# Start-up reordering: the identity load on the sync queue under its own semaphore, input transposes before the gain vectors, and the lower-bound softmax moved after the first split

A Trainium2 kernel in raw Bass, reviewed for correctness before it was run.

## The reference

~~~python
import math
import jax, jax.numpy as jnp
from jax import lax
import numpy as np
D_MODEL = 1024
BATCH = 1
SEQ = 512
DEPTH = 1
ATT_HEADS = 8
ATT_KV_HEADS = 2
ATT_HEAD_DIM = 64
ROT_DIM = ATT_HEAD_DIM // 4
ROPE_THETA = 500000.0
WINDOW = 128
ATT_BLOCK = 128
HG_HEADS = 4
HG_DIM = 128
HG_CHUNK = 64
ATT_WIDTH = ATT_HEADS * ATT_HEAD_DIM
KV_WIDTH = ATT_KV_HEADS * ATT_HEAD_DIM
HG_WIDTH = HG_HEADS * HG_DIM
MIX_WIDTH = ATT_WIDTH + HG_WIDTH
IN_SIZES = (ATT_WIDTH, KV_WIDTH, KV_WIDTH, HG_WIDTH, HG_WIDTH, HG_WIDTH, HG_WIDTH, HG_WIDTH)
IN_WIDTH = ATT_WIDTH + 2 * KV_WIDTH + 5 * HG_WIDTH
D_FF = 2816
FFN_RES_WEIGHT = 0.5
EPS = 1e-6
NEG_INF = -1e30
kernel_name = "hymba_swa_hgrn2_macaron_encoder"
def rmsnorm(x, w):
    xf = x.astype(jnp.float32)
    y = xf * lax.rsqrt(jnp.mean(xf * xf, axis=-1, keepdims=True) + EPS)
    return (y * w.astype(jnp.float32)).astype(x.dtype)
def swiglu(x, w_gate, w_up, w_down):
    return (jax.nn.silu(x @ w_gate) * (x @ w_up)) @ w_down
def partial_rope(t, pos):
    half = ROT_DIM // 2
    inv_freq = jnp.exp(-math.log(ROPE_THETA) * jnp.arange(half, dtype=jnp.float32) * 2.0 / ROT_DIM)
    ang = pos[:, None] * inv_freq[None, :]
    cos = jnp.cos(ang)[None, :, None, :]
    sin = jnp.sin(ang)[None, :, None, :]
    tf = t.astype(jnp.float32)
    t1, t2, rest = tf[..., :half], tf[..., half:ROT_DIM], tf[..., ROT_DIM:]
    return jnp.concatenate([t1 * cos - t2 * sin, t2 * cos + t1 * sin, rest], axis=-1).astype(t.dtype)
def windowed_gqa_sink(q, k, v, sink):
    B, S = q.shape[0], q.shape[1]
    nb = S // ATT_BLOCK
    G = ATT_HEADS // ATT_KV_HEADS
    qb = q.reshape(B, nb, ATT_BLOCK, ATT_KV_HEADS, G, ATT_HEAD_DIM)
    pad = ((0, 0), (ATT_BLOCK, ATT_BLOCK), (0, 0), (0, 0))
    kp = jnp.pad(k, pad).reshape(B, nb + 2, ATT_BLOCK, ATT_KV_HEADS, ATT_HEAD_DIM)
    vp = jnp.pad(v, pad).reshape(B, nb + 2, ATT_BLOCK, ATT_KV_HEADS, ATT_HEAD_DIM)
    def band(t):
        return jnp.concatenate([t[:, :-2], t[:, 1:-1], t[:, 2:]], axis=2)
    kb, vb = band(kp), band(vp)
    blk = jnp.arange(nb)
    q_pos = blk[:, None, None] * ATT_BLOCK + jnp.arange(ATT_BLOCK)[None, :, None]
    k_pos = blk[:, None, None] * ATT_BLOCK - ATT_BLOCK + jnp.arange(3 * ATT_BLOCK)[None, None, :]
    valid = (k_pos >= 0) & (k_pos < S) & (jnp.abs(k_pos - q_pos) <= WINDOW)
    sink_f = sink.astype(jnp.float32).reshape(ATT_KV_HEADS, G)[None, :, :, None, None]
    scale = ATT_HEAD_DIM ** -0.5
    def one_block(args):
        qn, kn, vn, mn = args
        s = jnp.einsum('bqhgd,bkhd->bhgqk', qn, kn).astype(jnp.float32) * scale
        s = jnp.where(mn, s, NEG_INF)
        m = jnp.maximum(jnp.max(s, axis=-1, keepdims=True), sink_f)
        p = jnp.exp(s - m)
        p = p / (jnp.sum(p, axis=-1, keepdims=True) + jnp.exp(sink_f - m))
        return jnp.einsum('bhgqk,bkhd->bqhgd', p.astype(vn.dtype), vn)
    o = lax.map(one_block, (jnp.moveaxis(qb, 1, 0), jnp.moveaxis(kb, 1, 0), jnp.moveaxis(vb, 1, 0), valid))
    return jnp.moveaxis(o, 0, 1).reshape(B, S, ATT_WIDTH)
def gla_chunk_scan(q, k, v, log_f):
    B, S, H, DK = q.shape
    DV = v.shape[-1]
    n = S // HG_CHUNK
    def chunks(t):
        return t.reshape(B, n, HG_CHUNK, H, t.shape[-1]).transpose(1, 0, 3, 2, 4)
    mask = jnp.tril(jnp.ones((HG_CHUNK, HG_CHUNK), dtype=bool))[:, :, None]
    def step(state, xs):
        qc, kc, vc, gc = xs
        b = jnp.cumsum(gc, axis=2)
        decay = jnp.exp(jnp.where(mask, b[:, :, :, None, :] - b[:, :, None, :, :], NEG_INF))
        scores = jnp.einsum('bhtsk,bhsk->bhts', qc[:, :, :, None, :] * decay, kc)
        o = (jnp.einsum('bhts,bhsv->bhtv', scores, vc)
             + jnp.einsum('bhtk,bhkv->bhtv', qc * jnp.exp(b), state))
        b_last = b[:, :, -1:, :]
        state = (state * jnp.exp(b_last)[:, :, 0, :, None]
                 + jnp.einsum('bhsk,bhsv->bhkv', kc * jnp.exp(b_last - b), vc))
        return state, o
    state0 = jnp.zeros((B, H, DK, DV), jnp.float32)
    _, o = lax.scan(step, state0, (chunks(q), chunks(k), chunks(v), chunks(log_f)))
    return o.transpose(1, 0, 3, 2, 4).reshape(B, S, H, DV)
def hgrn2_direction(q, v, f_logit, lb):
    f = lb + (1.0 - lb) * jax.nn.sigmoid(f_logit)
    return gla_chunk_scan(q, 1.0 - f, v, jnp.log(f))
def layer_lower_bound(lb_raw, layer):
    return jnp.cumsum(jax.nn.softmax(lb_raw.astype(jnp.float32), axis=0), axis=0)[layer]
def hybrid_mixer(u, w_in, attn_sink, attn_out_norm, lb_fwd, lb_bwd, hg_out_norm, w_out, layer):
    B, S, _ = u.shape
    proj = u @ w_in
    cuts, acc = [], 0
    for size in IN_SIZES[:-1]:
        acc += size
        cuts.append(acc)
    q, k, v, hq, hf_fwd, hf_bwd, hi, hg = jnp.split(proj, cuts, axis=-1)
    pos = jnp.arange(S, dtype=jnp.float32)
    q = partial_rope(q.reshape(B, S, ATT_HEADS, ATT_HEAD_DIM), pos)
    k = partial_rope(k.reshape(B, S, ATT_KV_HEADS, ATT_HEAD_DIM), pos)
    v = v.reshape(B, S, ATT_KV_HEADS, ATT_HEAD_DIM)
    att = rmsnorm(windowed_gqa_sink(q, k, v, attn_sink), attn_out_norm)
    heads = lambda t: t.reshape(B, S, HG_HEADS, HG_DIM).astype(jnp.float32)
    qh = jax.nn.sigmoid(heads(hq))
    vh = jax.nn.silu(heads(hi))
    lbf = layer_lower_bound(lb_fwd, layer).reshape(HG_HEADS, HG_DIM)
    lbb = layer_lower_bound(lb_bwd, layer).reshape(HG_HEADS, HG_DIM)
    o_fwd = hgrn2_direction(qh, vh, heads(hf_fwd), lbf)
    flip = lambda t: jnp.flip(t, axis=1)
    o_bwd = flip(hgrn2_direction(flip(qh), flip(vh), flip(heads(hf_bwd)), lbb))
    o = rmsnorm(o_fwd + o_bwd, hg_out_norm) * jax.nn.silu(heads(hg))
    hgo = o.reshape(B, S, HG_WIDTH).astype(u.dtype)
    return jnp.concatenate([att, hgo], axis=-1) @ w_out
def setup_inputs(seed: int = 0) -> dict:
    key = jax.random.key(seed)
    ks = jax.random.split(key, 24)
    f32 = jnp.float32
    def w(k, shape, fan_in):
        return jax.random.normal(k, shape, f32) * (fan_in ** -0.5)
    def gain(k, shape):
        return 1.0 + 0.02 * jax.random.normal(k, shape, f32)
    return {
        "x": jax.random.normal(ks[0], (BATCH, SEQ, D_MODEL), f32),
        "ffn1_pre_norm": gain(ks[1], (DEPTH, D_MODEL)),
        "ffn1_post_norm": gain(ks[2], (DEPTH, D_MODEL)),
        "ffn1_w_gate": w(ks[3], (DEPTH, D_MODEL, D_FF), D_MODEL),
        "ffn1_w_up": w(ks[4], (DEPTH, D_MODEL, D_FF), D_MODEL),
        "ffn1_w_down": w(ks[5], (DEPTH, D_FF, D_MODEL), D_FF),
        "mix_pre_norm": gain(ks[6], (DEPTH, D_MODEL)),
        "mix_post_norm": gain(ks[7], (DEPTH, D_MODEL)),
        "w_in": w(ks[8], (DEPTH, D_MODEL, IN_WIDTH), D_MODEL),
        "attn_sink": 0.5 * jax.random.normal(ks[9], (DEPTH, ATT_HEADS), f32),
        "attn_out_norm": gain(ks[10], (DEPTH, ATT_WIDTH)),
        "hgrn_lb_fwd": 0.1 * jax.random.normal(ks[11], (DEPTH + 1, HG_WIDTH), f32),
        "hgrn_lb_bwd": 0.1 * jax.random.normal(ks[12], (DEPTH + 1, HG_WIDTH), f32),
        "hgrn_out_norm": gain(ks[13], (DEPTH, HG_DIM)),
        "w_out": w(ks[14], (DEPTH, MIX_WIDTH, D_MODEL), MIX_WIDTH),
        "ffn2_pre_norm": gain(ks[15], (DEPTH, D_MODEL)),
        "ffn2_post_norm": gain(ks[16], (DEPTH, D_MODEL)),
        "ffn2_w_gate": w(ks[17], (DEPTH, D_MODEL, D_FF), D_MODEL),
        "ffn2_w_up": w(ks[18], (DEPTH, D_MODEL, D_FF), D_MODEL),
        "ffn2_w_down": w(ks[19], (DEPTH, D_FF, D_MODEL), D_FF),
    }
def reference(x, ffn1_pre_norm, ffn1_post_norm, ffn1_w_gate, ffn1_w_up, ffn1_w_down,
              mix_pre_norm, mix_post_norm, w_in, attn_sink, attn_out_norm,
              hgrn_lb_fwd, hgrn_lb_bwd, hgrn_out_norm, w_out,
              ffn2_pre_norm, ffn2_post_norm, ffn2_w_gate, ffn2_w_up, ffn2_w_down):
    for l in range(DEPTH):
        h = swiglu(rmsnorm(x, ffn1_pre_norm[l]), ffn1_w_gate[l], ffn1_w_up[l], ffn1_w_down[l])
        x = x + FFN_RES_WEIGHT * rmsnorm(h, ffn1_post_norm[l])
        h = hybrid_mixer(rmsnorm(x, mix_pre_norm[l]), w_in[l], attn_sink[l], attn_out_norm[l],
                         hgrn_lb_fwd, hgrn_lb_bwd, hgrn_out_norm[l], w_out[l], l)
        x = x + rmsnorm(h, mix_post_norm[l])
        h = swiglu(rmsnorm(x, ffn2_pre_norm[l]), ffn2_w_gate[l], ffn2_w_up[l], ffn2_w_down[l])
        x = x + FFN_RES_WEIGHT * rmsnorm(h, ffn2_post_norm[l])
    return x
_drawn_inputs = setup_inputs
def setup_inputs(seed=0):
    import zlib
    import numpy as np
    out = dict(_drawn_inputs(seed))
    spreads = {}
    factors = {'ffn1_pre_norm': 3.014,
     'ffn1_post_norm': 4.543,
     'mix_post_norm': 11.357,
     'attn_sink': 8.0,
     'attn_out_norm': 55.595,
     'hgrn_lb_fwd': 153.344,
     'hgrn_lb_bwd': 32.487,
     'hgrn_out_norm': 95.633,
     'ffn2_pre_norm': 19.771,
     'ffn2_post_norm': 121.066}
    for name, (base, spread) in spreads.items():
        noise = np.random.default_rng([zlib.crc32(name.encode()), seed]).standard_normal(out[name].shape)
        drawn = base * np.exp(spread * noise) if base else spread * noise
        out[name] = __import__('jax').numpy.asarray(drawn.astype(out[name].dtype))
    for name, factor in factors.items():
        out[name] = (out[name] * factor).astype(out[name].dtype)
    return out
~~~

## The kernel before

This version passed the check below.

Parts that the change does not touch are left out, as marked.

~~~python
import numpy as np
import concourse.bass as bass
from concourse import mybir
from contextlib import ExitStack
P = 128
TOK = 512
D = 1024
F = 2816
KD = D // P
KF = F // P
TT = TOK // P
HQ, HKV, DH = 8, 2, 64
G = HQ // HKV
NH = 4
ROT = 16
THETA = 500000.0
WINDOW = 128
EPS = 1e-6
SCALE = DH ** -0.5
NSLOT = 4
KSPLIT = ((0, 8), (8, 7), (15, 7))
BIG = 8e30
SLOT = KD * P
C_Q, C_K, C_V = 0, 512, 640
C_HQ, C_HFF, C_HFB, C_HI, C_HG = 768, 1280, 1792, 2304, 2816
N_UP = 2 * KF
N_DOWN = len(KSPLIT) * KD
FFN1 = 0
MIX = N_UP + N_DOWN
MIX_UNITS = 26
OUT = MIX + MIX_UNITS
# ... lines 32 to 62 left out
def host_tables():
# ... lines 64 to 91 left out
    return {
        "t_square": np.ascontiguousarray(np.concatenate([ident, swap, band], 1)),
        "t_rope": np.ascontiguousarray(np.concatenate([cos, sin], 1)),
        "t_mask": np.ascontiguousarray(np.stack(levels, 1)),
    }
def encoder_layer(nc, io, out):
    fp32, f32r, u8 = mybir.dt.float32, mybir.dt.float32r, mybir.dt.uint8
    ALU, ACT, AX = mybir.AluOpType, mybir.ActivationFunctionType, mybir.AxisListType
    ctx = ExitStack()
    with ctx:
        def sb(name, shape, dt=fp32, to=ctx):
            return to.enter_context(nc.sbuf_tensor(name, shape, dt))
        def sem(name):
            return ctx.enter_context(nc.semaphore(name))
        xT = sb("xT", [P, KD, TOK])
        raw = sb("raw", [P, NSLOT, SLOT])
        WH, WL = sb("WH", [P, NSLOT, SLOT], f32r), sb("WL", [P, NSLOT, SLOT], f32r)
        NV = 6 * KD + 4 * NH + 4
        vec_rows = sb("vec_rows", [NV, P])
        vecs = sb("vecs", [P, NV])
        gains = vecs[:, 0:6 * KD].rearrange("p (v k) -> p v k", k=KD)
        lbr = vecs[:, 6 * KD:6 * KD + 4 * NH].rearrange("p (d r h) -> p d r h", d=2, r=2)
        attgain = vecs[:, 6 * KD + 4 * NH:NV]
        sink = sb("sink", [P, HQ])
        HGN = sb("HGN", [P, P])
        small = sb("small", [P, 256])
        ident = sb("ident", [P, P])
        ones, eps = sb("ones", [P, 1]), sb("eps", [P, 1])
        rt_root, rt = sb("rt_root", [P, 6, TT]), sb("rt", [P, 6, TT])
        RSB = sb("RSB", [P, TOK])
        TMP = sb("TMP", [P, 2, TOK])
        SQ = sb("SQ", [P, 2, TOK])
        SQX = sb("SQX", [P, 2, TOK])
        SS, SSX = sb("SS", [P, TOK]), sb("SSX", [P, TOK])
        XH = sb("XH", [P, KD, TOK], f32r)
        with nc.sbuf_tensor("YB", [P, KD, TOK], fp32) as YB:
            pass
        XL = sb("XL", [P, KD, TOK], f32r)
        ps = [ctx.enter_context(nc.psum_tensor(f"ps{b}", [P, 512], fp32)) for b in range(8)]
        STAT, BC = ps[6], ps[7]
        turn = (ps[4], ps[5], ps[7])
        def place(*wanted):
            with ExitStack() as region:
                return [region.enter_context(nc.sbuf_tensor(n, s, d)) for n, s, d in wanted]
# ... lines 136 to 145 left out
        *_, HGATE, ATT, S, PT = place(
            *[(n + "_", s, d) for n, s, d in common], ("HGATE", [P, TT, TOK], fp32), ("ATT", [P, TT, TOK], fp32),
            ("S", [P, 2, HQ, 3 * P], fp32), ("PT", [P, 2, 3 * P], fp32))
        mask_in, = place(("mask_in", [P, 7, TOK], fp32))
        YM, = place(("YM", [P, KD, TOK], fp32))
        lbm, lbs = small[:, 0:8], small[:, 8:16]
        lb, lb1 = small[:, 16:24], small[:, 24:32]
        m8, nm8, l8, e8, r8 = ([small[:, 48 + 16 * n + 8 * b:56 + 16 * n + 8 * b] for b in range(2)] for n in range(5))
        oss, oroot, orr = (small[:, 128 + 16 * n:144 + 16 * n] for n in range(3))
        ass, aroot, arr = (small[:, 176 + 4 * n:180 + 4 * n] for n in range(3))
        MIX_ORDER = [4, 5, 6, 7, 0, 1, 2, 3]
        OUT_BANK = [ps[b] for b in (2, 3, 4, 5, 0, 1, 0, 1)]
        BACK = [[ps[b] for b in (0, 1, 2, 3)], [ps[b] for b in (4, 5, 6, 0)]]
        raw_full = [sem(f"raw_full{s}") for s in range(NSLOT)]
        hi_done, lo_done = sem("hi_done"), sem("lo_done")
        unit_used = sem("unit_used")
        second_full = [sem(f"second_full{j}") for j in range(G)]
        const_in, mix_in, x_in = sem("const_in"), sem("mix_in"), [sem(f"x_in{c}") for c in range(TT)]
        CONST_IN, MIX_IN = 12 * 16, 4 * 16
        set_up = sem("set_up")
        lo_first = sem("lo_first")
        x_turned = sem("x_turned")
        x_ready, xh_ready, xl_ready = sem("x_ready"), sem("xh_ready"), sem("xl_ready")
        x_squared, x_summed = sem("x_squared"), sem("x_summed")
        y_copied, y_squared, y_summed = sem("y_copied"), sem("y_squared"), sem("y_summed")
        stat_ready, root_ready, rt_ready, bc_ready, rsb_ready = (
            sem(n) for n in ("stat_ready", "root_ready", "rt_ready", "bc_ready", "rsb_ready"))
        gate_scaled, up_scaled, gate_sig, h_ready = (sem(n) for n in ("gate_scaled", "up_scaled", "gate_sig", "h_ready"))
        vchain, achain, pchain = sem("vchain"), sem("achain"), sem("pchain")
        proj_taken, proj_sig = sem("proj_taken"), sem("proj_sig")
        base_ready, tree_ready = sem("base_ready"), sem("tree_ready")
        scores_ready, scores_masked, scores_copied = sem("scores_ready"), sem("scores_masked"), sem("scores_copied")
        pv_done, o_copied = sem("pv_done"), sem("o_copied")
        rot_ready, rope_done, va_turned, va_ready = (sem(n) for n in ("rot_ready", "rope_done", "va_turned", "va_ready"))
        s_ready, s_max, s_exp, s_soft = (sem(n) for n in ("s_ready", "s_max", "s_exp", "s_soft"))
        s_norm = sem("s_norm")
        pt_ready, pt_even, pt_odd, att_pv_done, att_copied = (
            sem(n) for n in ("pt_ready", "pt_even", "pt_odd", "att_pv_done", "att_copied"))
        nm_ready, att_sq, osq, oroot_ready, mix_turned, mixh, mixl = (
            sem(n) for n in ("nm_ready", "att_sq", "osq", "oroot_ready", "mix_turned", "mixh", "mixl"))
        att_sum, att_stat, aroot_ready, arr_ready, att_bc, att_tmp = (
            sem(n) for n in ("att_sum", "att_stat", "aroot_ready", "arr_ready", "att_bc", "att_tmp"))
        orr_ready, hg_final = sem("orr_ready"), sem("hg_final")
        wide_sig, vecs_turned = sem("wide_sig"), sem("vecs_turned")
        out_turned, out_copied, out_copied_v, stored = (sem(n) for n in ("out_turned", "out_copied", "out_copied_v", "stored"))
        lb_max, lb_exp = sem("lb_max"), sem("lb_exp")
        w_of = {s: (io[f"ffn{s}_w_gate"][0].rearrange("(k p) f -> p k f", p=P),
                    io[f"ffn{s}_w_up"][0].rearrange("(k p) f -> p k f", p=P),
                    io[f"ffn{s}_w_down"][0].rearrange("(k p) f -> p k f", p=P)) for s in (1, 2)}
        w_in = io["w_in"][0].rearrange("(k p) f -> p k f", p=P)
        w_out = io["w_out"][0].rearrange("(k p) f -> p k f", p=P)
        MIXU, SCHEDULE = mixer_units(), mixer_schedule()
        NARROW = [n for n, u in enumerate(MIXU) if u[0] not in ("hi", "hg")]
        TURNED = [n for n, u in enumerate(MIXU) if u[0] in ("k", "q")]
        HEADED = [n for n, u in enumerate(MIXU) if u[0] == "head"]
# ... lines 201 to 209 left out
        ALL_TAKEN = len(NARROW) + TT
# ... lines 211 to 214 left out
        def _(sp):
            def load(n, quarter, src):
                if n >= NSLOT:
                    sp.wait_ge(lo_done, quarter * NSLOT + (n - NSLOT + 1))
                nk = src.shape[1]
                dst = raw[:, n % NSLOT, 0:nk * src.shape[2]].rearrange("p (k f) -> p k f", k=nk)
                sp.dma_start(dst, src).then_inc(raw_full[n % NSLOT], 16)
            def load_pair(n, j):
                sp.wait_ge(lo_done, n - NSLOT + 1)
                dst = raw[:, n % NSLOT, :].rearrange("p (k s d) -> p s k d", k=KD, s=HKV)
                for s, full in enumerate((raw_full[n % NSLOT], second_full[j])):
                    c = C_Q + (s * G + j) * DH
                    sp.dma_start(dst[:, s], w_in[:, :, c:c + DH]).then_inc(full, 16)
            def load_ffn(s, first):
                gate, up, down = w_of[s]
                for b in range(NSLOT):
                    load(first + b, 0, (gate, up)[b % 2][:, :, (b // 2) * P:(b // 2 + 1) * P])
                with sp.Fori(0, KF // 2 - 1) as i:
                    for b in range(NSLOT):
                        load(first + NSLOT + b, i, (gate, up)[b % 2][:, :, bass.ds(i * (2 * P) + (2 + b // 2) * P, P)])
                for m in range(KD):
                    for u, (k0, nk) in enumerate(KSPLIT):
                        load(first + N_UP + len(KSPLIT) * m + u, 0, down[:, k0:k0 + nk, m * P:(m + 1) * P])
            for c in range(TT):
                sp.dma_start(xin[:, c, :], io["x"][0, c * P:(c + 1) * P, :]).then_inc(x_in[c], 16)
            load_ffn(1, FFN1)
            for u, unit in enumerate(MIXU):
                if u == NSLOT:
                    sp.wait_ge(unit_used, MIX)
                    sp.dma_start(mask_in[:, :, :], io["t_mask"]).then_inc(mix_in, 16)
                    sp.dma_start(rope[:, :, :], io["t_rope"].rearrange("p (a t) -> p a t", a=2)).then_inc(mix_in, 16)
                    sp.dma_start(swap[:, :], io["t_square"][:, P:2 * P]).then_inc(mix_in, 16)
                    sp.dma_start(band[:, :], io["t_square"][:, 2 * P:5 * P]).then_inc(mix_in, 16)
                if unit[0] == "q":
                    load_pair(MIX + u, unit[1])
                elif unit[0] in ("hi", "hg"):
                    c = C_HI if unit[0] == "hi" else C_HG
                    load(MIX + u, 0, w_in[:, unit[1]:unit[1] + 2, c:c + 4 * P])
                else:
                    c = (C_HQ, C_HFF, C_HFB)[unit[2]] + unit[1] * P if unit[0] == "head" else {"k": C_K, "v": C_V}[unit[0]]
                    load(MIX + u, 0, w_in[:, :, c:c + P])
            for m in range(KD):
                load(OUT + m, 0, w_out[:, :, m * P:(m + 1) * P])
            load_ffn(2, FFN2)
            for half, c, copied, count in ((0, 0, out_copied, 1), (0, 1, out_copied, 2), (0, 2, out_copied, 3), (0, 3, out_copied, 4),
                                           (1, 0, out_copied_v, 1), (1, 1, out_copied, 5), (1, 2, out_copied_v, 2), (1, 3, out_copied, 6)):
                sp.wait_ge(copied, count)
                f = slice(half * 512, (half + 1) * 512)
                sp.dma_start(out[0, c * P:(c + 1) * P, f], xout[:, c, f]).then_inc(stored, 16)
            sp.wait_ge(stored, 8 * 16)
        @block.gpsimd
        def _(pool):
            def lo(n, quarter, size):
                pool.wait_ge(hi_done, quarter * NSLOT + (n + 1))
                s = n % NSLOT
                if n == 2:
                    pool.wait_ge(lo_first, 2)
                pool.tensor_tensor(WL[:, s, 0:size], raw[:, s, 0:size], WH[:, s, 0:size].bitcast(fp32),
                                   ALU.subtract).then_inc(lo_done, 3 if n == 2 else 1)
            def sum_x(e):
                if e:
# ... lines 276 to 316 left out
        def _(act):
            def hi(n, quarter=0, size=SLOT):
# ... lines 319 to 323 left out
                s = n % NSLOT
                nc.scalar.activation(WH[:, s, 0:size], raw[:, s, 0:size], ACT.Copy).then_inc(hi_done, 1)
            def unit_size(n):
                for f in (FFN1, FFN2):
# ... lines 328 to 335 left out
            def root(s):
                act.wait_ge(stat_ready, s + 1)
                nc.scalar.activation(rt_root[:, s, :], STAT[:, 0:TT], ACT.Sqrt, bias=eps[:, :], scale=1.0 / D).then_inc(root_ready, 1)
            def preload(func):
                nc.scalar.activation(small[:, 33:34], eps[:, :], func)
            def split_high(e, k):
                act.wait_ge(x_ready, KD * e + k + 1)
                if e < 3:
                    if not k and e:
                        act.wait_ge(unit_used, (FFN1 + N_UP + N_DOWN, OUT + KD)[e - 1])
                    nc.scalar.activation(XH[:, k, :], xT[:, k, :], ACT.Copy, scale=gains[:, 2 * e, k:k + 1]).then_inc(xh_ready, 1)
                    if k >= 2:
                        act.wait_ge(x_summed, KD * e + k - 1)
                    nc.scalar.activation(SQX[:, k % 2, :], xT[:, k, :], ACT.Square).then_inc(x_squared, 1)
            def square_y(m, count, buf):
                act.wait_ge(y_copied, count + m + 3)
                if m >= 2 or count:
                    act.wait_ge(y_summed, count + m - 1)
                nc.scalar.activation(SQ[:, m % 2, :], buf[:, m, :], ACT.Square).then_inc(y_squared, 1)
            def ffn(f, first):
                for k in range(KD):
                    split_high(2 * f, k)
                root(4 * f)
                preload(ACT.Sigmoid)
                def sig(j, a):
                    act.wait_ge(gate_scaled, j)
                    nc.scalar.activation(SQX[:, a, :], TMP[:, a, :], ACT.Sigmoid).then_inc(gate_sig, 1)
                with act.Fori(0, KF // 2 - 1) as i:
                    for a in range(2):
                        for b in range(2):
                            hi(first + NSLOT + 2 * a + b, i)
                        sig(i * 2 + (KF * f + a + 1), a)
                done[0] = first + N_UP
                for a in range(2):
                    ahead(first + N_UP + 2 * a + 1)
                    sig(KF * f + KF - 2 + a + 1, a)
                preload(ACT.Sqrt)
                for m in range(KD):
                    ahead(first + N_UP + 3 * m + 6)
                    square_y(m, 16 * f, YB)
            act.dma_start(ident[:, :], io["t_square"][:, 0:P]).then_inc(const_in, 16)
            row = 0
            for name in ("ffn1_pre_norm", "ffn1_post_norm", "mix_pre_norm", "mix_post_norm", "ffn2_pre_norm", "ffn2_post_norm"):
                act.dma_start(vec_rows[row:row + KD, :], io[name][0].rearrange("(k p) -> k p", p=P)).then_inc(const_in, 16)
                row += KD
            for name in ("hgrn_lb_fwd", "hgrn_lb_bwd"):
                act.dma_start(vec_rows[row:row + 2 * NH, :], io[name].rearrange("r (h p) -> (r h) p", p=P)).then_inc(const_in, 16)
                row += 2 * NH
            act.dma_start(vec_rows[row:row + 4, :], io["attn_out_norm"][0].rearrange("(k p) -> k p", p=P)).then_inc(const_in, 16)
            act.dma_start(sink[:, :], io["attn_sink"][0].partition_broadcast(P)).then_inc(const_in, 16)
            act.dma_start(HGN[:, :], io["hgrn_out_norm"][0].partition_broadcast(P)).then_inc(const_in, 16)
            act.wait_ge(lb_max, 1)
            nc.scalar.activation(lbr, lbr, ACT.Exp).then_inc(lb_exp, 1)
            ahead(3)
            act.wait_ge(set_up, 1)
            ffn(0, FFN1)
            root(1)
            for k in range(KD):
                split_high(1, k)
            root(2)
            preload(ACT.Sigmoid)
            nsig = [0]
            def wide_sigmoid(used, before):
                act.wait_ge(unit_used, used)
                for c in range(TT):
                    if c >= 2:
                        act.wait_ge(proj_taken, before + c - 1)
                    nc.scalar.activation(SQX[:, c % 2, :], ps[c][:, :], ACT.Sigmoid, scale=rt[:, 2, c:c + 1]).then_inc(wide_sig, 1)
            def head_sigmoid(n):
                h, t = MIXU[n][1:]
                act.wait_ge(proj_taken, taken(n))
# ... lines 407 to 435 left out
            act.wait_ge(osq, TT)
            nc.scalar.activation(oroot, oss, ACT.Sqrt, bias=eps[:, :], scale=1.0 / P).then_inc(oroot_ready, 1)
            preload(ACT.Exp)
            ahead(OUT + 2)
            def split_mix(i):
# ... lines 441 to 447 left out
            for b in range(TT + 1):
                if b < TT:
                    act.wait_ge(nm_ready, b + 1)
                for n in range(HQ):
                    if b > 1 and n == 3:
                        split_mix(b - 2)
                    if b < TT:
                        nk = 3 if 0 < b < TT - 1 else 2
                        w = S[:, b % 2, n, 0:nk * P]
                        nc.scalar.activation(w, w, ACT.Exp, bias=nm8[b % 2][:, n:n + 1], scale=SCALE,
                                             accum_out=l8[b % 2][:, n:n + 1]).then_inc(s_exp, 1)
                        if n == HQ - 1:
                            nc.scalar.activation(e8[b % 2], e8[b % 2], ACT.Exp).then_inc(s_soft, 1)
                    if b and n % 2:
                        c = b - 1
# ... lines 463 to 480 left out
            act.wait_ge(att_stat, 1)
            nc.scalar.activation(aroot, STAT[:, TT:2 * TT], ACT.Sqrt, bias=eps[:, :], scale=1.0 / (HQ * DH)).then_inc(aroot_ready, 1)
            for i in range(4, KD):
                split_mix(i)
# ... lines 485 to 490 left out
            for half, c in ((0, 0), (0, 1), (0, 2), (0, 3), (1, 1), (1, 3)):
                act.wait_ge(out_turned, half + 1)
                nc.scalar.activation(xout[:, c, half * 512:(half + 1) * 512], BACK[half][c][:, :], ACT.Copy).then_inc(out_copied, 1)
        @block.tensor
        def _(pe):
            def three(dst, s, k, xh, xl, first, last):
                w = slice(k * P, (k + 1) * P)
                nc.tensor.matmul(dst, WH[:, s, w], xh, start=first, stop=False)
                nc.tensor.matmul(dst, WH[:, s, w], xl, start=False, stop=False)
                return nc.tensor.matmul(dst, WL[:, s, w], xh, start=False, stop=last)
            def abreast(first, banks, e):
                for k in range(KD):
                    pe.wait_ge(xl_ready, KD * e + k + 1)
                    pe.wait_ge(xh_ready, KD * e + k + 1)
                    if k == KD - (1 if e else 2):
                        stat(2 * e, SSX, x_summed, KD * e + KD)
                    if k == KD - 1 and not e:
                        spread(0)
                    for u, bank in enumerate(banks):
                        if not k and first + u < 2:
                            pe.wait_ge(lo_first, first + u + 1)
                        elif not k:
                            pe.wait_ge(lo_done, first + u + 1)
                        mm = three(bank[:, :], (first + u) % NSLOT, k, XH[:, k, :], XL[:, k, :], not k, k == KD - 1)
                        if k == KD - 1:
                            mm.then_inc(unit_used, 1)
                if e:
                    spread(2 * e)
            def stat(s, sums, ready, count):
                pe.wait_ge(ready, count)
                for c in range(TT):
                    mm = nc.tensor.matmul(STAT[:, c:c + 1], sums[:, c * P:(c + 1) * P], ones[:, :], start=True, stop=True)
                mm.then_inc(stat_ready, 1)
            def spread(s):
                pe.wait_ge(rt_ready, s + 1)
                for c in range(TT):
                    mm = nc.tensor.matmul(BC[:, c * P:(c + 1) * P], rt[:, s, c:c + 1].broadcast_to([P, P]), ident[:, :],
                                          start=True, stop=True)
                mm.then_inc(bc_ready, 1)
            def half(n, bank, p):
                if not p:
                    pe.wait_ge(lo_done, n + 1)
                for k in range(KD // 2 * p, KD // 2 * (p + 1)):
                    mm = three(bank[:, :], n % NSLOT, k, XH[:, k, :], XL[:, k, :], not k, k == KD - 1)
                if p:
                    mm.then_inc(unit_used, 1)
            def whole(n, quarter, bank, xh, xl, k0=0, nk=KD, first=True, last=True):
                pe.wait_ge(lo_done, quarter * NSLOT + (n + 1))
                for k in range(nk):
                    mm = three(bank[:, :], n % NSLOT, k, xh[:, k0 + k, :], xl[:, k0 + k, :],
                               first and not k, last and k == nk - 1)
                mm.then_inc(unit_used, 1)
            def ffn(f, first):
                abreast(first, ps[0:4], 2 * f)
                with pe.Fori(0, KF // 2 - 1) as i:
                    for a in range(2):
                        pe.wait_ge(up_scaled, i * 2 + (KF * f + a + 1))
                        for b in range(2):
                            whole(first + NSLOT + 2 * a + b, i, ps[2 * a + b], XH, XL)
                hh, hl = hid[f]
                with pe.Fori(0, 2) as i:
                    for m in range(4):
                        for u, (k0, nk) in enumerate(KSPLIT):
                            if m == 0:
                                pe.wait_ge(h_ready, KF * f + min(k0 + nk, KF))
                            if not u:
                                pe.wait_ge(y_copied, i * 4 + (16 * f + m + 1))
                            whole(first + N_UP + 3 * m + u, i * 3, ps[4 + m % 2], hh, hl, k0, nk, not u, u == 2)
                stat(4 * f + 1, SS, y_summed, 16 * f + KD)
                spread(4 * f + 1)
            pe.wait_ge(const_in, CONST_IN)
            nc.tensor.transpose(ps[6][:, 0:NV], vec_rows[:, :], ident[0:NV, 0:NV]).then_inc(vecs_turned, 1)
            for k in range(KD):
                if k >= 3:
                    pe.wait_ge(x_ready, k - 2)
                for c in range(TT):
                    if not k:
                        pe.wait_ge(x_in[c], 16)
                    mm = nc.tensor.transpose(turn[k % 3][:, c * P:(c + 1) * P], xin[:, c, k * P:(k + 1) * P], ident[:, :])
                mm.then_inc(x_turned, 1)
            ffn(0, FFN1)
            def wide(n, k0, cs):
                s = n % NSLOT
                for c in cs:
                    for kk in range(2):
                        k, w, t = k0 + kk, slice(kk * 512, (kk + 1) * 512), slice(c * P, (c + 1) * P)
                        nc.tensor.matmul(ps[c][:, :], XH[:, k, t], WH[:, s, w], start=not k, stop=False)
                        nc.tensor.matmul(ps[c][:, :], XL[:, k, t], WH[:, s, w], start=False, stop=False)
                        mm = nc.tensor.matmul(ps[c][:, :], XH[:, k, t], WL[:, s, w], start=False, stop=k == KD - 1)
                if TT - 1 in cs:
                    mm.then_inc(unit_used, 1)
            def level_side(h, lv, side):
# ... lines 583 to 585 left out
            def scores(h, g):
# ... lines 587 to 598 left out
                if g == 0:
                    for c in range(TT):
                        t = slice(c * P, (c + 1) * P)
                        mm = nc.tensor.matmul(to[:, t], KS[:, b, t], Qh[:, b, t], start=True, stop=True)
                elif g < 8:
                    for side in range(2):
                        q = level_side(h, g - 1, side)
                        for c in range(TT):
                            mm = nc.tensor.matmul(to[:, side * 256 + c * 64:side * 256 + (c + 1) * 64],
                                                  W[:, b, 2 if side else 1, c * P:(c + 1) * P], q[:, c], start=True, stop=True)
                elif g == 8:
                    for c in range(TT):
                        o = c ^ 1
                        fwd = o > c
                        mm = nc.tensor.matmul(to[:, c * P:(c + 1) * P], W[:, b, 2 if fwd else 1, c * P:(c + 1) * P],
                                              W[:, b, 0 if fwd else 3, o * P:(o + 1) * P], start=True, stop=True)
                else:
                    back = g - 9
                    o = 256 * (1 - back)
                    for c in range(2):
                        ck = 2 * back + c
                        mm = nc.tensor.matmul(to[:, c * 256:(c + 1) * 256], W[:, b, 1 if back else 2, ck * P:(ck + 1) * P],
                                              W[:, b, 3 if back else 0, o:o + 256], start=True, stop=True)
                mm.then_inc(scores_ready, 1)
            def values(h):
# ... lines 624 to 632 left out
                for t in range(TT):
                    for n, c in enumerate(range(TT)):
# ... lines 635 to 638 left out
                        else:
                            at = (c % 2) * 256 + (t % 2) * P
                            s = SX[:, 1 + c // 2, at:at + P]
                        mm = nc.tensor.matmul(BC[:, t * P:(t + 1) * P], s, V[:, c, h * P:(h + 1) * P],
                                              start=not n, stop=n == TT - 1)
                mm.then_inc(pv_done, 1)
            def turn_unit(n):
# ... lines 646 to 652 left out
                else:
                    r = TURNED.index(n)
                    pe.wait_ge(mix_in, MIX_IN)
                    if r:
                        pe.wait_ge(rope_done, r)
                    nc.tensor.matmul(ps[6][:, :], swap[:, :], tmp, start=True, stop=True).then_inc(rot_ready, 1)
            abreast(MIX, ps[0:3], 1)
            pe.wait_ge(proj_taken, 3)
# ... lines 661 to 774 left out
            for k in range(KD):
                pe.wait_ge(x_ready, 3 * KD + k + 1)
                for c in range(TT):
                    if k == KD // 2 and c == TT - 1:
                        pe.wait_ge(out_copied, 1)
                    bank = BACK[k // 4][c]
                    mm = nc.tensor.transpose(bank[:, k % 4 * P:(k % 4 + 1) * P], xT[:, k, c * P:(c + 1) * P], ident[:, :])
                if k % 4 == 3:
                    mm.then_inc(out_turned, 1)
        @block.vector
        def _(dve):
            steps = [0]
            def step(ins):
                ins.then_inc(vchain, 1)
                steps[0] += 1
                dve.wait_ge(vchain, steps[0])
            def split_low(e, k):
                dve.wait_ge(xh_ready, KD * e + k + 1)
                nc.vector.scalar_tensor_tensor(out=XL[:, k, :], in0=xT[:, k, :], scalar=gains[:, 2 * e, k:k + 1],
                                               in1=XH[:, k, :].bitcast(fp32), op0=ALU.mult, op1=ALU.subtract).then_inc(xl_ready, 1)
            def inverse(s):
                dve.wait_ge(root_ready, s + 1)
# ... lines 797 to 802 left out
            def add_norm(e, buf):
# ... lines 804 to 806 left out
                for k in range(KD):
                    step(nc.vector.tensor_tensor(TMP[:, k % 2, :], buf[:, k, :], BC[:, :], ALU.mult))
                    nc.vector.scalar_tensor_tensor(out=xT[:, k, :], in0=TMP[:, k % 2, :], scalar=gains[:, s, k:k + 1],
                                                   in1=xT[:, k, :], op0=ALU.mult, op1=ALU.add).then_inc(x_ready, 1)
                    if k and e < 3:
                        split_low(e, k - 1)
                if e < 3:
                    split_low(e, KD - 1)
            def clear_sum():
                step(nc.vector.memset(SS[:, :], 0.0))
# ... lines 817 to 829 left out
            def ffn(f, first):
# ... lines 831 to 834 left out
                with dve.Fori(0, KF // 2) as i:
                    for a in range(2):
                        n = i * 2 + (KF * f + a + 1)
                        dve.wait_ge(unit_used, i * NSLOT + (first + 2 * a + 1))
                        nc.vector.tensor_tensor(TMP[:, a, :], ps[2 * a][:, :], RSB[:, :], ALU.mult).then_inc(gate_scaled, 1)
                        dve.wait_ge(unit_used, i * NSLOT + (first + 2 * a + 2))
                        nc.vector.tensor_tensor(SQ[:, a, :], ps[2 * a + 1][:, :], RSB[:, :], ALU.mult).then_inc(up_scaled, 1)
                        dve.wait_ge(up_scaled, n)
                        nc.vector.tensor_tensor(SQ[:, a, :], SQ[:, a, :], TMP[:, a, :], ALU.mult).then_inc(vchain, 1)
                        dve.wait_ge(vchain, i * 6 + (base + 3 * a + 1))
                        dve.wait_ge(gate_sig, n)
                        nc.vector.tensor_tensor(SQ[:, a, :], SQ[:, a, :], SQX[:, a, :], ALU.mult).then_inc(vchain, 1)
                        dve.wait_ge(vchain, i * 6 + (base + 3 * a + 2))
                        j = i * 2 + a
                        nc.vector.tensor_copy(hh[:, j, :], SQ[:, a, :]).then_inc(vchain, 1)
                        dve.wait_ge(vchain, i * 6 + (base + 3 * a + 3))
                        nc.vector.tensor_tensor(hl[:, j, :], SQ[:, a, :], hh[:, j, :].bitcast(fp32), ALU.subtract).then_inc(h_ready, 1)
                steps[0] += 3 * KF
                for m in range(KD):
                    take_y(m, first + N_UP + len(KSPLIT) * (m + 1), 16 * f, YB)
            nc.vector.memset(ones[:, :], 1.0).then_inc(y_copied, 1)
            nc.vector.memset(eps[:, :], EPS).then_inc(y_copied, 1)
            dve.wait_ge(vecs_turned, 1)
            step(nc.vector.tensor_copy(vecs[:, :], ps[6][:, 0:NV]))
            nc.vector.tensor_scalar(gains[:, 1, :], gains[:, 1, :], 0.5, None, ALU.mult)
            step(nc.vector.tensor_scalar(gains[:, 5, :], gains[:, 5, :], 0.5, None, ALU.mult))
            step(nc.vector.tensor_tensor(lbm.rearrange("p (d h) -> p d h", d=2), lbr[:, :, 0, :], lbr[:, :, 1, :], ALU.max))
            nc.vector.tensor_tensor(lbr[:, :, 0, :], lbr[:, :, 0, :], lbm.rearrange("p (d h) -> p d h", d=2), ALU.subtract)
            nc.vector.tensor_tensor(lbr[:, :, 1, :], lbr[:, :, 1, :], lbm.rearrange("p (d h) -> p d h", d=2),
                                    ALU.subtract).then_inc(lb_max, 1)
            dve.wait_ge(const_in, CONST_IN)
            nc.vector.memset(small[:, 32:33], 0.0).then_inc(set_up, 1)
            dve.wait_ge(lb_exp, 1)
            step(nc.vector.tensor_tensor(lbs.rearrange("p (d h) -> p d h", d=2), lbr[:, :, 0, :], lbr[:, :, 1, :], ALU.add))
            step(nc.vector.reciprocal(lbs, lbs))
            step(nc.vector.tensor_tensor(lb.rearrange("p (d h) -> p d h", d=2), lbr[:, :, 0, :],
                                         lbs.rearrange("p (d h) -> p d h", d=2), ALU.mult))
            step(nc.vector.tensor_scalar(lb1, lb, -1.0, 1.0, ALU.mult, ALU.add))
            for k in range(KD):
                dve.wait_ge(x_turned, k + 1)
                nc.vector.tensor_copy(xT[:, k, :], turn[k % 3][:, :]).then_inc(x_ready, 1)
                if k in (1, 2):
                    u = k - 1
                    dve.wait_ge(hi_done, u + 1)
                    nc.vector.tensor_tensor(WL[:, u, :], raw[:, u, :], WH[:, u, :].bitcast(fp32), ALU.subtract).then_inc(lo_first, 1)
                if k:
                    split_low(0, k - 1)
            split_low(0, KD - 1)
            ffn(0, FFN1)
            add_norm(1, YB)
            take_rms(1)
            def scale_unit(n):
                i = NARROW.index(n)
                dve.wait_ge(unit_used, MIX + n + 1)
                if i >= 2:
                    last = NARROW[i - 2]
                    if MIXU[last][0] == "head":
                        dve.wait_ge(proj_sig, HEADED.index(last) + 1)
                    elif MIXU[last][0] == "v":
                        dve.wait_ge(va_turned, 1)
                    else:
                        dve.wait_ge(rot_ready, TURNED.index(last) + 1)
                nc.vector.tensor_tensor(TMP[:, i % 2, :], ps[bank_of(n)][:, :], RSB[:, :], ALU.mult).then_inc(proj_taken, 1)
            def gates(h):
                b = h % 2
                dve.wait_ge(proj_sig, 3 * h + 3)
# ... lines 901 to 910 left out
            GOFF = [0, 0, 256, 384, 448, 480, 496, 504, 508]
# ... lines 912 to 934 left out
            def diagonal(h):
# ... lines 936 to 938 left out
                nc.vector.tensor_tensor(SD[:, :].rearrange("p (c t) -> p c t", c=TT),
                                        ps[4 + 11 * h % 2][:, :].rearrange("p (c t) -> p c t", c=TT),
                                        ident[:, :].unsqueeze(1).broadcast_to([P, TT, P]), ALU.mult).then_inc(scores_masked, 1)
            def take_level(h, lv):
                half = 1 << lv
# ... lines 944 to 965 left out
            gates(0)
            dve.wait_ge(mix_in, MIX_IN)
            step(nc.vector.tensor_copy(masks[:, :, :], mask_in[:, :, :]))
            values_in(MIX + 3 + 4, V, False)
# ... lines 970 to 995 left out
            def att_shift(b):
# ... lines 997 to 1000 left out
                nc.vector.tensor_scalar(nm8[e], m8[e], -1.0, None, ALU.mult)
                nc.vector.tensor_tensor(by_pair(e8[e]), sk, by_pair(m8[e]), ALU.subtract).then_inc(nm_ready, 1)
            def weights_sum(b):
                e = b % 2
# ... lines 1005 to 1080 left out
def kernel(**inputs):
# ... lines 1082 to 1086 left out
    io = {name: nc.dram_tensor(name, a.shape, mybir.dt.from_np(a.dtype), kind="ExternalInput").ap() for name, a in arrays.items()}
    out = nc.dram_tensor("out", (1, TOK, D), mybir.dt.float32, kind="ExternalOutput").ap()
# ... lines 1089 to 1092 left out
~~~

## The change

The change shortens the path from launch to the first matmul. The identity matrix is loaded first on the sync queue under its own semaphore, so the first three x transposes no longer wait for the eleven small vector loads. VectorE copies those three blocks and prepares the first two low weight halves before it unpacks the gains. The lower-bound exponential moves behind the eight input splits on ScalarE, followed by a square-root table preload, and its VectorE tail moves behind the low splits.

~~~diff
--- before.py
+++ after.py
@@ -160,10 +160,10 @@
         hi_done, lo_done = sem("hi_done"), sem("lo_done")
         unit_used = sem("unit_used")
         second_full = [sem(f"second_full{j}") for j in range(G)]
         const_in, mix_in, x_in = sem("const_in"), sem("mix_in"), [sem(f"x_in{c}") for c in range(TT)]
-        CONST_IN, MIX_IN = 12 * 16, 4 * 16
-        set_up = sem("set_up")
+        CONST_IN, MIX_IN = 11 * 16, 4 * 16
+        ident_in, set_up = sem("ident_in"), sem("set_up")
         lo_first = sem("lo_first")
         x_turned = sem("x_turned")
         x_ready, xh_ready, xl_ready = sem("x_ready"), sem("xh_ready"), sem("xl_ready")
         x_squared, x_summed = sem("x_squared"), sem("x_summed")
@@ -234,8 +234,9 @@
                         load(first + NSLOT + b, i, (gate, up)[b % 2][:, :, bass.ds(i * (2 * P) + (2 + b // 2) * P, P)])
                 for m in range(KD):
                     for u, (k0, nk) in enumerate(KSPLIT):
                         load(first + N_UP + len(KSPLIT) * m + u, 0, down[:, k0:k0 + nk, m * P:(m + 1) * P])
+            sp.dma_start(ident[:, :], io["t_square"][:, 0:P]).then_inc(ident_in, 16)
             for c in range(TT):
                 sp.dma_start(xin[:, c, :], io["x"][0, c * P:(c + 1) * P, :]).then_inc(x_in[c], 16)
             load_ffn(1, FFN1)
             for u, unit in enumerate(MIXU):
@@ -354,8 +355,12 @@
                 nc.scalar.activation(SQ[:, m % 2, :], buf[:, m, :], ACT.Square).then_inc(y_squared, 1)
             def ffn(f, first):
                 for k in range(KD):
                     split_high(2 * f, k)
+                if not f:
+                    act.wait_ge(lb_max, 1)
+                    nc.scalar.activation(lbr, lbr, ACT.Exp).then_inc(lb_exp, 1)
+                    preload(ACT.Sqrt)
                 root(4 * f)
                 preload(ACT.Sigmoid)
                 def sig(j, a):
                     act.wait_ge(gate_scaled, j)
@@ -372,9 +377,8 @@
                 preload(ACT.Sqrt)
                 for m in range(KD):
                     ahead(first + N_UP + 3 * m + 6)
                     square_y(m, 16 * f, YB)
-            act.dma_start(ident[:, :], io["t_square"][:, 0:P]).then_inc(const_in, 16)
             row = 0
             for name in ("ffn1_pre_norm", "ffn1_post_norm", "mix_pre_norm", "mix_post_norm", "ffn2_pre_norm", "ffn2_post_norm"):
                 act.dma_start(vec_rows[row:row + KD, :], io[name][0].rearrange("(k p) -> k p", p=P)).then_inc(const_in, 16)
                 row += KD
@@ -383,10 +387,8 @@
                 row += 2 * NH
             act.dma_start(vec_rows[row:row + 4, :], io["attn_out_norm"][0].rearrange("(k p) -> k p", p=P)).then_inc(const_in, 16)
             act.dma_start(sink[:, :], io["attn_sink"][0].partition_broadcast(P)).then_inc(const_in, 16)
             act.dma_start(HGN[:, :], io["hgrn_out_norm"][0].partition_broadcast(P)).then_inc(const_in, 16)
-            act.wait_ge(lb_max, 1)
-            nc.scalar.activation(lbr, lbr, ACT.Exp).then_inc(lb_exp, 1)
             ahead(3)
             act.wait_ge(set_up, 1)
             ffn(0, FFN1)
             root(1)
@@ -557,11 +559,13 @@
                                 pe.wait_ge(y_copied, i * 4 + (16 * f + m + 1))
                             whole(first + N_UP + 3 * m + u, i * 3, ps[4 + m % 2], hh, hl, k0, nk, not u, u == 2)
                 stat(4 * f + 1, SS, y_summed, 16 * f + KD)
                 spread(4 * f + 1)
-            pe.wait_ge(const_in, CONST_IN)
-            nc.tensor.transpose(ps[6][:, 0:NV], vec_rows[:, :], ident[0:NV, 0:NV]).then_inc(vecs_turned, 1)
+            pe.wait_ge(ident_in, 16)
             for k in range(KD):
+                if k == 3:
+                    pe.wait_ge(const_in, CONST_IN)
+                    nc.tensor.transpose(ps[6][:, 0:NV], vec_rows[:, :], ident[0:NV, 0:NV]).then_inc(vecs_turned, 1)
                 if k >= 3:
                     pe.wait_ge(x_ready, k - 2)
                 for c in range(TT):
                     if not k:
@@ -853,8 +857,16 @@
                 for m in range(KD):
                     take_y(m, first + N_UP + len(KSPLIT) * (m + 1), 16 * f, YB)
             nc.vector.memset(ones[:, :], 1.0).then_inc(y_copied, 1)
             nc.vector.memset(eps[:, :], EPS).then_inc(y_copied, 1)
+            def take_x(k):
+                dve.wait_ge(x_turned, k + 1)
+                nc.vector.tensor_copy(xT[:, k, :], turn[k % 3][:, :]).then_inc(x_ready, 1)
+            for k in range(3):
+                take_x(k)
+            for u in range(2):
+                dve.wait_ge(hi_done, u + 1)
+                nc.vector.tensor_tensor(WL[:, u, :], raw[:, u, :], WH[:, u, :].bitcast(fp32), ALU.subtract).then_inc(lo_first, 1)
             dve.wait_ge(vecs_turned, 1)
             step(nc.vector.tensor_copy(vecs[:, :], ps[6][:, 0:NV]))
             nc.vector.tensor_scalar(gains[:, 1, :], gains[:, 1, :], 0.5, None, ALU.mult)
             step(nc.vector.tensor_scalar(gains[:, 5, :], gains[:, 5, :], 0.5, None, ALU.mult))
@@ -863,24 +875,20 @@
             nc.vector.tensor_tensor(lbr[:, :, 1, :], lbr[:, :, 1, :], lbm.rearrange("p (d h) -> p d h", d=2),
                                     ALU.subtract).then_inc(lb_max, 1)
             dve.wait_ge(const_in, CONST_IN)
             nc.vector.memset(small[:, 32:33], 0.0).then_inc(set_up, 1)
+            for k in range(KD):
+                if k >= 3:
+                    take_x(k)
+                if k:
+                    split_low(0, k - 1)
+            split_low(0, KD - 1)
             dve.wait_ge(lb_exp, 1)
             step(nc.vector.tensor_tensor(lbs.rearrange("p (d h) -> p d h", d=2), lbr[:, :, 0, :], lbr[:, :, 1, :], ALU.add))
             step(nc.vector.reciprocal(lbs, lbs))
             step(nc.vector.tensor_tensor(lb.rearrange("p (d h) -> p d h", d=2), lbr[:, :, 0, :],
                                          lbs.rearrange("p (d h) -> p d h", d=2), ALU.mult))
             step(nc.vector.tensor_scalar(lb1, lb, -1.0, 1.0, ALU.mult, ALU.add))
-            for k in range(KD):
-                dve.wait_ge(x_turned, k + 1)
-                nc.vector.tensor_copy(xT[:, k, :], turn[k % 3][:, :]).then_inc(x_ready, 1)
-                if k in (1, 2):
-                    u = k - 1
-                    dve.wait_ge(hi_done, u + 1)
-                    nc.vector.tensor_tensor(WL[:, u, :], raw[:, u, :], WH[:, u, :].bitcast(fp32), ALU.subtract).then_inc(lo_first, 1)
-                if k:
-                    split_low(0, k - 1)
-            split_low(0, KD - 1)
             ffn(0, FFN1)
             add_norm(1, YB)
             take_rms(1)
             def scale_unit(n):
~~~

## The check

The check is the build for the chip, then a run in the instruction-level simulator with its race detector on. The run must end, and the outputs must be finite and agree with the reference within bounds. The ways it can end:

A. it passes
B. a data race: two accesses to the same memory (SBUF, PSUM or DRAM) that nothing orders, a PSUM bank conflict among them
C. a semaphore race: a wait that different increments can meet, or an increment or clear that is not ordered with a wait and can change what the wait sees
D. deadlock or hang: instructions wait on each other for ever, whether the build finds the cycle, the simulator stops, or the run times out
E. NaN or inf turns up in an output or on the way
F. wrong values: finite, but they differ from the reference by more than the check allows
G. a read of memory that was never written or still holds another tile's data, or an access out of bounds
H. the build refuses the kernel: no space, an operand or instruction that the hardware rules do not allow, or a check of the builder such as low-precision accumulation
I. the chip stops the program with an error

## The review, before the run

**Load counts.** The scalar queue now issues six norm vectors, two lower-bound arrays, `attn_out_norm`, `sink` and `HGN`. That is 11 loads, matching `CONST_IN` at `11 * 16`. Both waiters ask for the full total, so no partial count can satisfy them. `ident_in` has one DMA and a wait for 16.

**`ident`.** TensorE runs `pe.wait_ge(ident_in, 16)` before every transpose. `diagonal` on VectorE also reads it, and `const_in` no longer covers that read. The order now comes through `x_turned`: TensorE increments it after its wait, and VectorE waits on it in `take_x`. This is safe if ordering is transitive, which the kernel already assumes elsewhere.

**PSUM.**
- `turn` is banks 4, 5, 7, and the vector transpose goes to bank 6.
- At k=3 TensorE fills bank 6 while VectorE may be reading 4, 5 or 7, so there is no shared bank.
- Bank reuse is guarded by `pe.wait_ge(x_ready, k - 2)`: k=3 needs 1, k=4 needs 2, k=5 needs 3, k=6 needs 4, k=7 needs 5. Each is the copy of the block three earlier.
- Bank 6 is next written by `stat(0)`, at k=6 of `abreast`, after `xl_ready` 7. VectorE reaches that after copying `vecs`.
- Bank 7 is next written by `spread(0)`, after `xl_ready` 8 and so after the copy of block 5.

**Deadlock.**
- VectorE first needs `x_turned` 1 to 3, which require only `ident` and x.
- It then needs `hi_done` 1 and 2. `ahead(3)` on ScalarE now precedes any wait on VectorE that is visible, and these first units fill fresh slots.
- `vecs_turned` needs only `const_in`, because TensorE issues that transpose before its k=3 wait on `x_ready`.
- VectorE then signals `lb_max` and `set_up`, which releases `split_high`.
- `split_low(0, 2)` needs `xh_ready` 3. ScalarE signals that before its `x_summed` wait. `take_x(3)` precedes it and needs only `x_ready` 1 on TensorE.
- After `split_low(0, 7)` VectorE waits for `lb_exp`. ScalarE reaches Exp after eight splits, with `lb_max` already met.
- `root(0)` waits for `stat_ready`, and TensorE obtains its inputs without needing the lower bounds. The chain closes without a cycle.

**Counts.** `x_ready` gets 3 + 5 = 8, `lo_first` gets 2, and `y_copied` still starts at 2. The `step` calls before `ffn` remain seven, so the `vchain` base is unchanged.

**Same-engine reads.** `split_low` reads `xT` written by VectorE itself. The `xh_ready` wait orders it, since ScalarE waited for that `x_ready`. `gains` is read only after the stepped copy of `vecs`. `lbr` passes VectorE, `lb_max`, ScalarE Exp, `lb_exp`, VectorE, with both handovers waited on.

**Weights.** `WL` slots 0 and 1 are still written after `hi_done`. GpSimd still waits `lo_first` 2 before its triple increment of `lo_done`, so raw slots are not refilled early.

**Uninitialised reads.** The new preload reads `eps`, whose memset precedes `set_up` on VectorE.

**Numerics.** The arithmetic is unchanged; only its position moves. Exp still precedes the sum, reciprocal and product.

**Least trusted place.** The new `preload(ACT.Sqrt)` and the following `preload(ACT.Sigmoid)` both write `small[:, 33:34]`. Between them stand only `root(0)` and its `stat_ready` wait. That count depends on the squares issued before the first preload, so no semaphore proves the first write finished. Both writes are on ScalarE, whose queue is strict FIFO per the Trainium skill's PSUM page, and nothing reads the column. The documented same-engine hazard (the skill's VectorE page) is read-after-write, not two ordered writes. A stricter detector could still report it.

Chances: A 82%, B 9%, C 2%, D 3%, E 1%, F 1%, G 1%, H 1%, I 0%.

Forecast: A

## The result

The version failed with a data race.

~~~text
RaceCondition: Single-core race (core 0)
WRITE(small) without proper synchronization with prior op WRITE(small) which is Activation instruction #33, but this WRITE is only synchronized with Activation instructions through #31.
Prior Instruction I-740 : ACT Activation out=[dt.float32@small_set+33:[[256, 128], [1, 1]]] in=[dt.float32@eps_set:[[1, 128], [1, 1]], 0, 1, 0] func=ActivationFunctionType.Sqrt 
Current Instruction I-743 : ACT Activation out=[dt.float32@small_set+33:[[256, 128], [1, 1]]] in=[dt.float32@eps_set:[[1, 128], [1, 1]], 0, 1, 0] func=ActivationFunctionType.Sigmoid 
~~~

## The repair

A later version passed the same check. Against the failing version:

~~~diff
--- before.py
+++ after.py
@@ -331,20 +331,22 @@
                 return SLOT
             done = [0]
             def ahead(n):
                 while done[0] <= min(n, FFN2 + N_UP + N_DOWN - 1):
                     hi(done[0], 0, unit_size(done[0]))
                     done[0] += 1
             def root(s):
                 act.wait_ge(stat_ready, s + 1)
                 nc.scalar.activation(rt_root[:, s, :], STAT[:, 0:TT], ACT.Sqrt, bias=eps[:, :], scale=1.0 / D).then_inc(root_ready, 1)
+            loaded = [0]
             def preload(func):
-                nc.scalar.activation(small[:, 33:34], eps[:, :], func)
+                nc.scalar.activation(small[:, 33 + loaded[0]:34 + loaded[0]], eps[:, :], func)
+                loaded[0] += 1
             def split_high(e, k):
                 act.wait_ge(x_ready, KD * e + k + 1)
                 if e < 3:
                     if not k and e:
                         act.wait_ge(unit_used, (FFN1 + N_UP + N_DOWN, OUT + KD)[e - 1])
                     nc.scalar.activation(XH[:, k, :], xT[:, k, :], ACT.Copy, scale=gains[:, 2 * e, k:k + 1]).then_inc(xh_ready, 1)
                     if k >= 2:
                         act.wait_ge(x_summed, KD * e + k - 1)
                     nc.scalar.activation(SQX[:, k % 2, :], xT[:, k, :], ACT.Square).then_inc(x_squared, 1)
~~~

## Why

`preload(func)` runs a one-column activation whose only visible purpose is to bring in an activation table. In the failing version every call writes the same column and raises no semaphore:

`nc.scalar.activation(small[:, 33:34], eps[:, :], func)`

The change adds a call in `ffn` for `f == 0`. ScalarE then runs, in order: eight `split_high` calls, the `Exp` on `lbr`, the new `preload(ACT.Sqrt)`, `root(0)`, and `preload(ACT.Sigmoid)`. The two preloads write `small[:, 33:34]`. They are the `Sqrt` and `Sigmoid` activations in the message.

Between them the only wait is in `root`: `act.wait_ge(stat_ready, s + 1)`. TensorE raises `stat_ready` in `stat(0, SSX, x_summed, KD)`, after `pe.wait_ge(ready, count)`. The lines that raise `x_summed` are left out. `SSX` sums the squares of x, and the last increment ScalarE gives to that chain is `x_squared` on the eighth `Square`. So the wait proves that ScalarE has finished up to that `Square` and nothing later. `Exp` raises `lb_exp`, but VectorE waits for it only after `split_low(0, KD - 1)`, and nothing on the way to `stat_ready` follows that wait. `root(0)` raises `root_ready`, which ScalarE does not wait for before the second preload.

The numbers in the message fit this. If the count takes DMA starts and activations but not waits, and starts at 1, ScalarE issues:
- 11 loads, numbers 1 to 11;
- 4 activations from `ahead(3)`, numbers 12 to 15;
- 8 times 2 activations from `split_high`, numbers 16 to 31;
- `Exp`, number 32;
- `preload(ACT.Sqrt)`, number 33.

The last `Square` is 31 and the first preload is 33, as the tool prints. The counting rule is inferred from this fit.

The old version used the same column and passed. Its first preload was the `Sigmoid` after `root(0)`. The next was the `Sqrt` after the gate loop, whose `gate_scaled` waits follow much later work. The change put two preloads either side of a wait that looks back past both `Exp` and the first preload.

The repair adds `loaded = [0]`, writes `small[:, 33 + loaded[0]:34 + loaded[0]]`, and increments `loaded[0]`. Each call gets its own column when the kernel is built, so no two preloads overlap and no order between them is needed. No visible call stands inside a `Fori`, so none repeats its address. In the visible layout columns 33 to 47 are free: 32 is the `set_up` memset and `m8` starts at 48.

This is a real removal of the conflict, not a hidden one. No visible line reads the column, so nothing in the code shown depends on which write lands last. The identity load, the new `CONST_IN`, the moved transposes and the moved softmax stay as they were in the passing version, so none of them is at fault.

Dropping the added `preload(ACT.Sqrt)` should also remove this pair, at the price of the early table load (not run). The evidence does not settle how many preloads the left-out lines hold, nor whether an outright wait on the first preload was considered cheap enough.

## On a chip

Harm to the output is unlikely: no line shown reads column 33, so either order of the two writes leaves the result the same. That rests on the visible code. The Trainium skill's PSUM page calls the ScalarE queue strict FIFO, but nothing shown states whether two unsynchronised ScalarE writes finish in order. The only objection on record is the checker's.

## The review in hindsight

The review found the exact pair and the reason, then forecast A and gave B only 9%. It wrote that both preloads "write `small[:, 33:34]`" and that "no semaphore proves the first write finished". That is the fault.

The wrong step followed: "The documented same-engine hazard (the skill's VectorE page) is read-after-write, not two ordered writes." It forecast as if the race detector accepts queue order for two ScalarE writes to a column nobody reads, though it added that a stricter detector could still report the pair. The check asks whether two accesses to the same memory are ordered. Neither the harmlessness of the value nor the FIFO queue answers that.

The code pointed the other way. `step` makes VectorE wait on its own `vchain` increment, and the gate loop waits on `up_scaled` before VectorE rewrites its own `SQ` slot. So in these VectorE sequences the kernel does not leave the order to the queue alone, although TensorE's accumulating matmuls in `three` write one bank with no wait between them. No line closed the suspicion about `preload`, and listing what `stat_ready` proves ends at the last `Square`, two activations before the first preload.

The rest held: the load counts, the `ident` order, the bank reuse and the absence of a cycle all stayed unchanged in the version that passed.

## What to carry to other kernels

When an instruction is added or moved, check its dummy outputs too. A scratch column that nobody reads is still a write, and the race detector here reported two ScalarE writes to it that no wait ordered.
For two such writes to one address, find the last instruction of the first writer's engine that the waits between them prove finished, and check that the first write is not later than it. For a ScalarE helper that always writes one address, make this check for every two calls. A separate address for each call removes the overlap between calls, provided that no loop repeats a call and that the new addresses overlap nothing else.
